# A change to a kernel

A Trainium2 kernel in raw Bass. Each change is traced through the code before it is run; then its result is given, and at the end why.

## The inputs

From the reference program:

~~~python
D_MODEL = 1024
BATCH = 1
SEQ = 256
DEPTH = 2
N_A_LAYERS = DEPTH // 2
N_B_LAYERS = DEPTH - N_A_LAYERS
EPS = 1e-6
NEG_INF = -1e30
GDN_QK_HEADS = 8
GDN_V_HEADS = 16
GDN_HEAD_DIM = 128
GDN_QK_DIM = GDN_QK_HEADS * GDN_HEAD_DIM
GDN_V_DIM = GDN_V_HEADS * GDN_HEAD_DIM
GDN_CONV_DIM = 2 * GDN_QK_DIM + GDN_V_DIM
GDN_IN_DIM = GDN_CONV_DIM + GDN_V_DIM + 2 * GDN_V_HEADS
GDN_CONV_WIDTH = 4
GDN_CHUNK = 64
SWA_Q_HEADS = 16
SWA_KV_HEADS = 4
SWA_GROUP = SWA_Q_HEADS // SWA_KV_HEADS
SWA_HEAD_DIM = 64
SWA_WINDOW = 128
SWA_BLOCK = 128
REL_BUCKETS = 32
REL_MAX_DISTANCE = 128
D_FF = 2816
FFN_CONV_WIDTH = 3
DEPTH_2 = 1
CHUNK = 64
Q_BLOCK = 128
GLA_HEADS = 4
GLA_DK = 128
GLA_DV = 256
GLA_LOWRANK = 16
GLA_GATE_TEMP = 16.0
MLA_HEADS = 8
MLA_Q_LORA = 384
MLA_KV_LORA = 256
MLA_NOPE = 128
MLA_ROPE = 64
MLA_V = 128
ROPE_THETA = 10000.0
D_FF_2 = ((8 * D_MODEL // 3 + 255) // 256) * 256
NORM_EPS = 1e-6
D_IN = sum(IN_SPLITS)
GLA_WIDTH = GLA_HEADS * GLA_DV
def setup_inputs(seed=0):
    out = dict(first_inputs(seed))
    for name, value in second_inputs(seed + 1).items():
        if name != "x":
            out[name + "_2"] = value
    return out
def setup_inputs(seed=0):
    import zlib
    import numpy as np
    out = dict(_drawn_inputs(seed))
    spreads = {}
    factors = {'kv_norm_w': 6.245,
     'b_norm_w': 8.0,
     'b_sinks': 15.092,
     'gla_norm_2': 27.816,
     'q_norm_2': 8.0,
     'kv_norm_2': 8.0,
     'b_gate_2': 8.0,
     'post_mix_norm_2': 3.307,
     'pre_ffn_norm_2': 3.408,
     'post_ffn_norm_2': 49.477,
     'b_a2_2': 3.87}
    for name, (base, spread) in spreads.items():
        noise = np.random.default_rng([zlib.crc32(name.encode()), seed]).standard_normal(out[name].shape)
        drawn = base * np.exp(spread * noise) if base else spread * noise
        out[name] = jnp.asarray(drawn.astype(out[name].dtype))
    for name, factor in factors.items():
        out[name] = (out[name] * factor).astype(out[name].dtype)
    return out
~~~

## The kernel

This version passes the check below. Parts that the changes do not touch are left out, as marked.

~~~python
from contextlib import ExitStack
import numpy as np
import concourse.bass as bass
from concourse import mybir
F32 = mybir.dt.float32
F32R = mybir.dt.float32r
I32 = mybir.dt.int32
ALU = mybir.AluOpType
ACT = mybir.ActivationFunctionType
AX = mybir.AxisListType
P = 128
SEQ, NT = 256, 2
D, KD = 1024, 8
UNIT = 1024
RING = 6
EPS = 1e-6
# ... lines 17 to 20 left out
FF, NF = 2816, 22
AH, AHD = 16, 64
GH, GDV = 4, 256
# ... lines 24 to 30 left out
BASE, _n = {}, 0
for _name, _count in PLAN:
    BASE[_name] = _n
    _n += _count
UNITS = _n
COLS = [("a_norm", 8), ("ffn0_norm", 8), ("kv_norm", 8), ("b_norm", 8), ("ffn1_norm", 8),
        ("pre_mix", 8), ("pre_ffn", 8), ("out_norm", 1), ("gla_norm", 2), ("q_norm", 3),
        ("kv2_norm", 2), ("conv_a", 32 * 4), ("conv0", 44 * 3), ("bias0", 44), ("conv1", 44 * 3),
        ("bias1", 44), ("final_col", 8), ("inv_freq", 1), ("rope_sign", 1), ("chunk_of", 2)]
COL, _n = {}, 0
for _name, _count in COLS:
    COL[_name] = _n
    _n += _count
NCOLS = _n
TABS = [("ident", 128), ("buckets", 384), ("ones", 128), ("tri", 128), ("future", 128),
        ("later", 128), ("chunk_mask", 384)]
TAB, _n = {}, 0
for _name, _count in TABS:
    TAB[_name] = _n
    _n += _count
NTABS = _n
# ... lines 52 to 58 stand in the diff
def build(nc, x, stream, cols, tabs, rows, w_a2, rel_table, positions, out, band_scratch):
    with ExitStack() as ctx:
        def sb(name, shape, dt=F32):
            return ctx.enter_context(nc.sbuf_tensor(name, shape, dt))
        def sem(name):
            return ctx.enter_context(nc.semaphore(name))
        def sems(stage, names):
            return Named(**{n: sem(f"{stage}_{n}") for n in names.split()})
        raw = sb("raw", [P, RING, UNIT])
        whi = sb("whi", [P, RING, UNIT], F32R)
        wlo = sb("wlo", [P, RING, UNIT], F32R)
        xpair = sb("xpair", [P, 16, 2 * SEQ], F32R)
        xhi, xlo = xpair[:, :, 0:SEQ], xpair[:, :, SEQ:2 * SEQ]
        fhi = sb("fhi", [P, 4, SEQ], F32R)
        flo = sb("flo", [P, 4, SEQ], F32R)
        rbc = sb("rbc", [P, SEQ])
        resid = sb("resid", [P, NT, D])
        scr = sb("scr", [P, NT, D])
# ... lines 77 to 81 left out
        stat = sb("stat", [P, 72])
# ... lines 83 to 93 left out
        ps = [ctx.enter_context(nc.psum_tensor(f"bank{b}", [P, 512], F32)) for b in range(6)]
        solve = ctx.enter_context(nc.psum_tensor("solve", [P, 1024], F32))
# ... lines 96 to 102 left out
        ident, ones, tri = tabv("ident"), tabv("ones"), tabv("tri")
        landed = [sem(f"landed{s}") for s in range(RING)]
        hi_ready, lo_ready, unit_done = sem("hi_ready"), sem("lo_ready"), sem("unit_done")
        def load_unit(sp, n):
            if not n.first:
                sp.wait_ge(lo_ready, n.u - RING + 1)
# ... lines 109 to 121 left out
        def refill(act, n):
            k = n if isinstance(n, Named) else unit(n)
            if isinstance(k.u, int) and k.u + RING >= UNITS:
                return
            round_unit(act, Named(u=k.u + RING, q=k.q + 1, s=k.s, first=False))
        def three(out_ap, a_hi, a_lo, b_hi, b_lo, start, stop):
            nc.tensor.matmul(out_ap, a_hi, b_hi, start=start, stop=False)
            nc.tensor.matmul(out_ap, a_hi, b_lo, start=False, stop=False)
            return nc.tensor.matmul(out_ap, a_lo, b_hi, start=False, stop=stop)
# ... lines 131 to 136 left out
        def pairs_still(pe, n, bank, on_the_way=None):
# ... lines 138 to 144 left out
        def weights_still(pe, n, outs, kts, xs, on_the_way=None):
# ... lines 146 to 156 left out
        def tokens_still(pe, n, banks, slots, width, ah, al, first, last, halves_first=False, bank_done=None):
            pe.wait_ge(lo_ready, n.u + 1)
            halves = len(banks[0])
            order = [(t, h) for t in range(NT) for h in range(halves)]
            if halves_first:
                order = [(t, h) for h in range(halves) for t in range(NT)]
            for t, h in order:
                tok = slice(t * P, t * P + P)
                for i, k in enumerate(slots):
                    w0 = (i * halves + h) * width
                    w = slice(w0, w0 + width)
                    mm = three(banks[t][h], ah[:, k, tok], al[:, k, tok], whi[:, n.s, w],
                               wlo[:, n.s, w], first and i == 0, last and i == len(slots) - 1)
                if bank_done and (t, h) != order[-1]:
                    mm.then_inc(bank_done, 1)
            mm.then_inc(unit_done, 1)
        def half_still(pe, n, h, slot, first, last=False):
            pe.wait_ge(lo_ready, n.u + 1)
            w = slice(h * 512, h * 512 + 512)
            for t in range(NT):
                tok = slice(t * P, t * P + P)
                mm = three(ACC[t][h], xhi[:, slot, tok], xlo[:, slot, tok], whi[:, n.s, w], wlo[:, n.s, w], first, last)
            return mm
        def chain(eng, name):
            s, n = sem(name), [0]
            def link(ins, done=None):
                if done is not None:
                    ins.then_inc(done, 1)
# ... lines 185 to 189 left out
        dve_link = chain(nc.vector, "dve_chain")
        act_link = chain(nc.scalar, "act_chain")
        root_tmp = sb("root_tmp", [P, 32])
        def inverse_root(dve, y, w, n, eps, tmp):
            dve_link(dve.tensor_scalar(w, w, 1.0 / n, eps, ALU.mult, ALU.add))
            dve_link(dve.tensor_scalar(y.bitcast(I32), w.bitcast(I32), -0.5, float(0x5F3759DF), ALU.mult, ALU.add))
            for _ in range(3):
                dve_link(dve.tensor_tensor(tmp, y, w, ALU.mult))
                dve_link(dve.scalar_tensor_tensor(tmp, tmp, -0.5, y, ALU.mult, ALU.mult))
                dve_link(dve.scalar_tensor_tensor(y, tmp, 1.5, y, ALU.add, ALU.mult))
        def inverse_root_of_one(dve, y, w, n, eps, tmp, done=None):
            dve_link(dve.tensor_scalar(w, w, -0.5 / n, -0.5 * eps, ALU.mult, ALU.add))
            dve_link(dve.tensor_scalar(y.bitcast(I32), w.bitcast(I32), -0.5,
                                       float(0x5F3759DF - 0x400000 - 0x40000000), ALU.mult, ALU.add))
            for i in range(3):
                dve_link(dve.scalar_tensor_tensor(tmp, w, y, y, ALU.mult, ALU.mult))
                dve_link(dve.scalar_tensor_tensor(y, tmp, 1.5, y, ALU.add, ALU.mult), done if i == 2 else None)
        TURNS = {"a": [("a_norm", 0)], "ffn0": [("ffn0_norm", 0)], "b": [("kv_norm", 0), ("b_norm", 8)],
                 "ffn1": [("ffn1_norm", 0)], "mix": [("pre_mix", 0)],
                 "gla": [("gla_norm", 0)], "mixed": [(None, 0)],
                 "ffn2": [("pre_ffn", 0)]}
        TR = sems("turn", "turned hi lo")
        RAW = {"ffn0": 0, "b": 1, "ffn1": 2, "mix": 3, "ffn2": 4}
        TB, _i, _c = {}, 0, 0
        for _k, _v in TURNS.items():
            _c += 8 * len(_v)
# ... lines 216 to 222 stand in the diff
            for _ in range(n // 4):
                pe.matmul(bank[:], ident, tab[:, 0:512], start=True, stop=True)
            for _ in range(n % 4):
                pe.matmul(bank[:, 0:P], ident, ident, start=True, stop=True)
        def split_of(key, copy=0):
            return lambda k: TB[key].split + 8 * copy + k + 1
        def hi_of(act, key, copy, k):
            name, slot = TURNS[key][copy]
            act.wait_ge(TR.turned, TB[key].turned + k // 2 + 1)
            if copy:
                act.wait_ge(TR.lo, split_of(key, copy - 1)(k | 1))
            act.activation(xhi[:, slot + k, :], turn_bank(key, k // 2)[:, k % 2 * SEQ:k % 2 * SEQ + SEQ],
                           ACT.Copy, scale=weight_of(name, k)).then_inc(TR.hi, 1)
        def lo_of(dve, key, copy, k):
            name, slot = TURNS[key][copy]
            dve.wait_ge(TR.hi, split_of(key, copy)(k | 1))
            dve.scalar_tensor_tensor(xlo[:, slot + k, :], turn_bank(key, k // 2)[:, k % 2 * SEQ:k % 2 * SEQ + SEQ],
                                     weight_of(name, k), xhi[:, slot + k, :].bitcast(F32), ALU.mult,
                                     ALU.subtract).then_inc(TR.lo, 1)
        NORMS = {k: i for i, k in enumerate(["a", "ffn0", "b", "ffn1", "final", "mix", "post_mix",
                                             "ffn2", "post_ffn"])}
        squares, rescaled = sem("squares"), sem("rescaled")
        HALVES = [(t, h, slice(h * 512, h * 512 + 512)) for t in range(NT) for h in range(2)]
        BANKS = [(t, h, slice(h * 512, h * 512 + 512)) for h in range(2) for t in range(NT)]
        RS = sems("resid", "bank added weighted root bcast copied shrunk finished")
        def root_of(key):
            b = 8 * NORMS[key]
            return stat[:, b + 4:b + 6]
        def square(act, key, i, src, junk):
            c = 8 * NORMS[key] + i
            act.activation(junk, src, ACT.Square, accum_out=stat[:, c:c + 1]).then_inc(squares, 1)
        def root_dve(dve, key, pad, done=None, first=None):
            b, n = 8 * NORMS[key], NORMS[key]
            y, w, tmp = root_of(key), pad[:, 0:2], pad[:, 2:4]
            dve.wait_ge(squares, 4 * n + 4)
            for t in range(NT):
                ins = dve.tensor_scalar(w[:, t:t + 1], stat[:, b + t:b + t + 1], stat[:, b + 2 + t:b + 3 + t],
                                        -0.5 / D, ALU.add, ALU.mult)
            dve_link(ins)
            if first is not None:
                for t in range(NT):
                    c = root_of(first)[:, t:t + 1]
                    ins = dve.tensor_scalar(w[:, t:t + 1], w[:, t:t + 1], c, c, ALU.mult, ALU.mult)
                dve_link(ins)
            dve_link(dve.tensor_scalar(w, w, -0.5 * EPS, None, ALU.add))
            dve_link(dve.tensor_scalar(y.bitcast(I32), w.bitcast(I32), -0.5,
                                       float(0x5F3759DF - 0x400000 - 0x40000000), ALU.mult, ALU.add))
            for i in range(3):
                for t in range(NT):
                    c = y[:, t:t + 1]
                    ins = dve.scalar_tensor_tensor(tmp[:, t:t + 1], w[:, t:t + 1], c, c, ALU.mult, ALU.mult)
                dve_link(ins)
                for t in range(NT):
                    c = y[:, t:t + 1]
                    ins = dve.scalar_tensor_tensor(c, tmp[:, t:t + 1], 1.5, c, ALU.add, ALU.mult)
                dve_link(ins, done if i == 2 else None)
        def raw_act(act, key, norm, last, junk=scr, beside=None):
            def square_of(n):
                t, h, cols = BANKS[n]
                act.wait_ge(RS.added, 4 * RAW[key] + n + 1)
                square(act, norm, n, resid[:, t, cols], junk[:, t, cols])
            square_of(0)
            square_of(1)
            for k in range(4):
                hi_of(act, key, 0, k)
            square_of(2)
            if key != "ffn2":
                refill(act, last - 1)
            if beside:
                beside()
            for k in (4, 5):
                hi_of(act, key, 0, k)
            square_of(3)
            for k in (6, 7):
                hi_of(act, key, 0, k)
            refill(act, last)
        def copy_root(act, key, bank):
            act.wait_ge(RS.bcast, RAW[key] + 1)
            act.activation(rbc[:], bank, ACT.Copy).then_inc(RS.copied, 1)
        def raw_dve(dve, key, last_unit):
            for n, (t, h, cols) in enumerate(BANKS):
                if n < 3:
                    dve.wait_ge(RS.bank, 3 * RAW[key] + n + 1)
                else:
                    for k in range(4):
                        lo_of(dve, key, 0, k)
                    dve.wait_ge(unit_done, last_unit + 1)
                dve.tensor_tensor(resid[:, t, cols], resid[:, t, cols], ACC[t][h], ALU.add).then_inc(RS.added, 1)
            for k in range(4, KD):
                lo_of(dve, key, 0, k)
        def turn_pair(pe, key, pair):
            pe.wait_ge(RS.added, 4 * RAW[key] + (4 if pair > 1 else 2))
            for k in (2 * pair, 2 * pair + 1):
                for t in range(NT):
# ... lines 317 to 322 stand in the diff
                    turn_pair(pe, next_key, 0)
                    turn_pair(pe, next_key, 1)
                tok = slice(t * P, t * P + P)
                for n, slot in zip(units, slots):
                    pe.wait_ge(lo_ready, n.u + 1)
                    mm = three(ACC[t][h], ah[:, slot, tok], al[:, slot, tok], whi[:, n.s, cols], wlo[:, n.s, cols],
                               False, n is units[1])
                    if i == 3:
                        mm.then_inc(unit_done, 1)
# ... lines 332 to 342 stand in the diff
                pe.wait_ge(TR.lo, split_of(key)(k))
                for n, o in zip(units, outs):
                    pe.wait_ge(lo_ready, n.u + 1)
                    w = slice(k * P, k * P + P)
                    if key == "b":
                        mm = three(o, whi[:, n.s, w], wlo[:, n.s, w], xhi[:, k, :], xlo[:, k, :], k == 0, k == KD - 1)
                    else:
                        mm = both(o, whi[:, n.s, w], wlo[:, n.s, w], k, k == 0, k == KD - 1)
                    if k == KD - 1:
                        mm.then_inc(unit_done, 1)
        def bcast_root(pe, key, norm, bank):
            pe.wait_ge(RS.root, RAW[key] + 1)
            for t in range(NT):
                mm = pe.matmul(bank[:, t * P:t * P + P], root_of(norm)[:, t:t + 1].broadcast_to([P, P]), ident,
                               start=True, stop=True)
            mm.then_inc(RS.bcast, 1)
        FS = sems("ffn", "low summed scaled first tap conv silu act hi lo")
# ... lines 360 to 362 left out
        def ffn_bank(j, half):
            return ps[4 + j % 2 * 2 + half]
# ... lines 365 to 368 left out
        ACC = [[ps[0][:], ps[1][:]], [ps[2][:], ps[3][:]]]
        def ffn_unit(f, j, i, what):
            b = BASE[f"ffn{f}"]
            if what == "down":
                return unit(b + (3 * j + 6 if j < NF - 5 else 2 * NF + j), 2 * i)
            half = 0 if what == "gate" else 1
            return unit(b + half + (2 * j if j < 2 else 3 * j - 2 if j < NF - 2 else 3 * j - 3 if j == NF - 2 else 3 * j - 4), 2 * i)
        FKEY = ("ffn0", "ffn1", "ffn2")
        def ffn_pe(pe, f, conv, next_key=None):
            s, key, before = FS, FKEY[f], NF * f
            if conv:
                first_gate_read, first_val_read = (s.conv, 2 * before + 1), (s.conv, 2 * before + 2)
            else:
                first_gate_read, first_val_read = (s.silu, before + 1), (s.act, before + 1)
            def up(j, i, on_the_way=None):
                for half, what in enumerate(("gate", "val")):
                    if j == 2:
                        pe.wait_ge(*(first_val_read if half else first_gate_read))
                    elif j > 2 and half == 0:
                        pe.wait_ge(s.act, before + j - 2 + 4 * i + 1)
                    elif j > 2:
                        pe.wait_ge(s.lo, before + j - 2 + 4 * i + 1)
                    pairs_still(pe, ffn_unit(f, j, i, what), ffn_bank(j, half), None if half else on_the_way)
            def down(j, i, first=False):
# ... lines 393 to 400 stand in the diff
            down(0, 0, first=True)
            with pe.Fori(0, 4) as i:
                for j in (3, 4, 5, 6):
                    up(j, i)
                    down(j - 2, i)
            up(19, 0)
            up(20, 0)
            up(21, 0)
            down(17, 0)
            down(18, 0)
            down(19, 0)
            pe.wait_ge(s.lo, before + NF)
            last_two_still(pe, [ffn_unit(f, j, 0, "down") for j in (NF - 2, NF - 1)], [(NF - 2) % 4, (NF - 1) % 4], fhi, flo,
                           BANKS if conv else HALVES, next_key)
        def ffn_act(act, f, conv, beside=None):
            s, before = FS, NF * f
            def low_part(j, i, half, n):
                act.wait_ge(unit_done, n.u + 1)
                if j >= 1:
                    act.wait_ge(s.summed, 2 * (before + j - 1 + 4 * i) + half + 1)
                act.activation(ffn_low[:, half, :], ffn_bank(j, half)[:, SEQ:2 * SEQ], ACT.Copy).then_inc(s.low, 1)
            def first_tap(j, i, half, dst):
# ... lines 423 to 426 left out
                if conv:
                    act.activation(dst[:, j % 2, :], src, ACT.Identity, bias=colv(f"bias{f}", tile + half * NF),
                                   scale=colv(f"conv{f}", 88 + tile + half * NF)).then_inc(s.first, 1)
                else:
                    act.activation(dst[:, j % 2, :], src, ACT.Silu).then_inc(s.silu, 1)
            def high_part(j, i):
                act.wait_ge(s.act, before + j + 4 * i + 1)
                if j >= 4:
                    act.wait_ge(unit_done, ffn_unit(f, j - 4, i, "down").u + 1)
                act.activation(fhi[:, j % 4, :], ffn_product(j), ACT.Copy).then_inc(s.hi, 1)
            def tile_of(j, i):
                gate, val = ffn_unit(f, j, i, "gate"), ffn_unit(f, j, i, "val")
# ... lines 439 to 512 left out
        CV = sems("conv", "root bcast root_copied scaled first conv silu square turned copied_k")
        GT = sems("gate", "copied ba rates absx logs g cum cum_copied masks")
# ... lines 515 to 651 left out
        def conv_first(act, b):
# ... lines 653 to 657 left out
            act.activation(cy[:, b % 2, :], proj_bank(b)[:, 0:SEQ], ACT.Copy,
                           scale=colv("conv_a", 96 + b)).then_inc(CV.first, 1)
# ... lines 660 to 678 left out
        def sum_squares(act, b):
            act.wait_ge(CV.turned, b + 1)
            for t in range(NT):
# ... lines 682 to 684 left out
                act.activation(csq, turn_bank_of(b)[:, t * P:t * P + P], ACT.Square,
                               accum_out=gsc[:, c:c + 1]).then_inc(CV.square, 1)
# ... lines 687 to 706 left out
        def scratch(bank, i, n=16):
            return bank[:, i * 32:i * 32 + n].rearrange("p (t g) -> p t g", t=NT)
        def key_roots(dve):
            w, tmp, rk = (scratch(ps[7], i) for i in (2, 3, 4))
# ... lines 711 to 720 left out
        def query_roots(dve):
            w, tmp = (scratch(ps[4], i) for i in range(2))
# ... lines 723 to 757 left out
        def products(pe, g):
# ... lines 759 to 763 left out
            for t in range(NT):
                tok = slice(t * P, t * P + P)
# ... lines 766 to 784 left out
        def z_pe(pe):
            def z_half(u, t):
                n, k, tok = unit(BASE["z"] + u), u % 4, slice(t * P, t * P + P)
# ... lines 788 to 812 left out
        def z_act(act):
# ... lines 814 to 820 left out
            def diagonals(half, blocks):
                act.wait_ge(DN.m_made, 4 * half + 4)
                ms = slice(16 * half, 16 * half + 16)
                for b in blocks:
                    own = slice(32 * b, 32 * b + 32)
# ... lines 826 to 843 left out
            def silu_z(c, order=(0, 1)):
                for t in order:
                    act.activation(ZS[:, t, c * 512:c * 512 + 512], z_bank(c, t)[:], ACT.Silu,
                                   scale=root_of("a")[:, t:t + 1]).then_inc(DN.z_silu, 1)
# ... lines 848 to 1149 left out
        def delta_dve(dve):
# ... lines 1151 to 1190 left out
            def gate(g):
# ... lines 1192 to 1199 left out
            def split(g):
# ... lines 1201 to 1245 left out
        PARTS = (slice(0, P), slice(P, 384))
# ... lines 1247 to 1251 left out
        SW = sems("swa", "bias rows cleared copied copied_v")
# ... lines 1253 to 1266 left out
        def swa_pe(pe):
            two_still(pe, "b", [unit(BASE["kv"] + b) for b in range(2)], [ps[b][:, 0:SEQ] for b in range(2)])
            for t in range(NT):
                if t:
                    pe.wait_ge(RS.copied, RAW["b"] + 1)
                for k in range(KD):
                    if t == 0 and k == 2:
                        bcast_root(pe, "b", "b", ps[3])
                    n, w, tok = unit(BASE["kv"] + 2 + k // 4), slice(k % 4 * SEQ, k % 4 * SEQ + SEQ), slice(t * P, t * P + P)
# ... lines 1276 to 1313 left out
            def wo_half(k, t):
                n, tok = unit(BASE["wo"] + k), slice(t * P, t * P + P)
# ... lines 1316 to 1338 left out
        def swa_act(act):
# ... lines 1340 to 1342 left out
            for t in range(NT):
                act.wait_ge(unit_done, BASE["kv"] + 4)
                act.activation(VN[:, t].rearrange("p g c -> p (g c)"), ps[2 + t][:, 0:SEQ], ACT.Copy,
                               scale=root_of("b")[:, t:t + 1]).then_inc(SW.copied_v, 1)
# ... lines 1347 to 1359 left out
            def split(b):
# ... lines 1361 to 1379 left out
        def swa_dve(dve):
# ... lines 1381 to 1390 left out
            def maxima(b):
# ... lines 1392 to 1394 left out
                for r in range(2):
                    for t, own in enumerate((slice(0, P + 1), slice(P + 1, 386))):
                        j = 2 * b + r
                        ins = dve.tensor_tensor_reduce(SP[b % 2][:, r, own], ps[4 + r][:, own],
                                                       bias_[:, j, t:t + (P + 1, SEQ + 1)[t]], 1.0, BIG, ALU.add, ALU.min,
                                                       accum_out=att(0, AH)[:, j, t:t + 1])
                ins.then_inc(AT.maxed, 1)
            def normalise(b):
                own = slice(2 * b, 2 * b + 2)
# ... lines 1404 to 1412 left out
            def split(b):
# ... lines 1414 to 1444 left out
        row_post, _t = carve(14336, D)
# ... lines 1446 to 1451 left out
        junk, _t = carve(0, NT, D)
        junk2, _t = carve(_t, NT, D)
        LS = [carve(12288 + 384 * i, 384)[0] for i in range(2)]
        LP, _t = carve(12288 + 768, 384)
        DC = att_stat[:, 0:16]
        OSQ, CSQ = att_stat[:, 32:48], att_stat[:, 64:72]
        CHUNKS = ("gk0", "gv0", "gv1", "gg0", "gg1", "gates0", "gates1", "gates2", "gates3")
        def block2_pe(pe):
# ... lines 1460 to 1511 left out
            for c, name in enumerate(CHUNKS):
                pair = (c + 1) % 2 * 2
# ... lines 1514 to 1572 left out
            def values(h):
                pe.wait_ge(AT.pt_copied, 8 + h + 1)
                if h >= 2:
                    pe.wait_ge(AT.lo, 8 + h - 1)
                o, own = ps[6 + h % 2], slice(h * P, h * P + P)
                pe.matmul(o[:, 0:SEQ], VM[:, 0, own], LP[:, 0:SEQ], start=True, stop=False)
                pe.matmul(o[:, P:SEQ], VM[:, 1, own], LP[:, SEQ:384], start=False, stop=True).then_inc(AT.outs, 1)
            def weights_turn(h):
# ... lines 1581 to 1585 left out
                mm.then_inc(AT.turned, 1)
            def turn_mixed(half):
                pe.wait_ge(MX.mixed, 2 * half + 2)
                for pair in (2 * half, 2 * half + 1):
# ... lines 1590 to 1593 left out
                    mm.then_inc(TR.turned, 1)
            pe.wait_ge(MX.up_copied, 4)
            for n in range(11):
# ... lines 1597 to 1599 left out
                elif n < 10:
                    pe.wait_ge(MX.ya_used, 4)
                    pe.wait_ge(AT.lo, 8 + n - 7)
                    tokens_still(pe, unit(BASE["omla"] + n - 8), ACC, [n], 512, xhi, xlo, n == 8, False)
                else:
                    pe.wait_ge(AT.lo, 8 + 3)
                    half_still(pe, unit(BASE["omla"] + 2), 0, 8 + 2, False)
                for lag, stage in ((0, scores), (2, weights_turn), (3, values)):
                    if 0 <= n - lag < MH:
                        stage(n - lag)
            for k in range(3, KD):
                pe.wait_ge(AT.lo, 8 + k + 1)
                mm = half_still(pe, unit(BASE["omla"] + k), 0, 8 + k, False, k == KD - 1)
            mm.then_inc(MX.omla_half, 1)
            for k in range(2, KD):
# ... lines 1615 to 1631 stand in the diff
                act.wait_ge(unit_done, last + 1)
                act.activation(dst, bank, func, scale=scale).then_inc(done, 1)
            def weighted_square(n):
                t, h, cols = BANKS[n]
                act.wait_ge(RS.weighted, n + 1)
                square(act, "mix", n, scr[:, t, cols], junk2[:, t, cols])
            raw_act(act, "mix", "final", BASE["cq"] - 1, junk, lambda: weighted_square(0))
            for n in (1, 2, 3):
                weighted_square(n)
            act.dma_start(W_A2[0:16, :], w_a2).then_inc(MX.w_a2, 16)
            r = root_of("mix")
            for k in range(3):
                refill(act, BASE["cq"] + k)
            act.wait_ge(RS.root, RAW["mix"] + 1)
# ... lines 1646 to 1656 left out
            for i, (src, width) in enumerate(((CQ, QL), (CKV, KVL))):
                for t in range(NT):
                    act.activation(LX[:, t, 0:width], src[:, t, :], ACT.Square,
                                   accum_out=CSQ[:, 2 * i + t:2 * i + t + 1]).then_inc(MX.c_squares, 1)
# ... lines 1661 to 1665 left out
            def chunk(c):
                name = CHUNKS[c]
                last = BASE[name[:-1]] + int(name[-1]) * 4 + 3
# ... lines 1669 to 1681 left out
            act.activation(DC, ps[7][:, 0:16], ACT.Exp, scale=1.0 / 16.0).then_inc(MX.decays, 1)
            chunk(1)
            for t, h, cols in BANKS:
                act.activation(resid[:, t, cols], scr[:, t, cols], ACT.Copy,
                               scale=root_of("final")[:, t:t + 1]).then_inc(rescaled, 1)
# ... lines 1687 to 1691 left out
            for n, (bank, name, ks, slot) in enumerate(((4, "q_norm", (0, 1), 8), (5, "q_norm", (2,), 10),
                                                        (6, "kv2_norm", (0, 1), 11))):
                act.wait_ge(MX.c_turned, n + 1)
                for i, k in enumerate(ks):
                    act.activation(xhi[:, slot + i, :], ps[bank][:, i * SEQ:i * SEQ + SEQ], ACT.Copy,
                                   scale=colv(name, k)).then_inc(MX.c_hi, 1)
            chunk(4)
            def squares_of(t):
                act.wait_ge(MX.o, t + 1)
                for h in range(GH):
                    own = slice(h * GDV, h * GDV + GDV)
                    ins = act.activation(OG[:, t, own], ps[4 + h // 2][:, h % 2 * GDV:h % 2 * GDV + GDV], ACT.Square,
                                         accum_out=OSQ[:, t * GH + h:t * GH + h + 1])
# ... lines 1705 to 1734 left out
            def exps(h):
                act.wait_ge(AT.maxed, 8 + h + 1)
                for t in range(NT):
                    own = LS[h % 2][:, PARTS[t]]
                    ins = act.activation(own, own, ACT.Exp, scale=-1.0, bias=att(0, MH)[:, h, t:t + 1], accum_out=att(1, MH)[:, h, t:t + 1])
                ins.then_inc(AT.exps, 1)
            def split(h):
                act.wait_ge(AT.outs, 8 + h + 1)
                act.activation(xhi[:, 8 + h, :], ps[6 + h % 2][:, 0:SEQ], ACT.Copy).then_inc(AT.hi, 1)
            def pt_copy(h):
                act.wait_ge(AT.turned, 8 + h + 1)
                if h:
                    act.wait_ge(AT.outs, 8 + h)
                act.activation(LP, ps[5][:, 0:384], ACT.Copy).then_inc(AT.pt_copied, 1)
            for n in range(11):
                if n < 10:
                    refill(act, BASE["ogla"] + n)
                if n == 0:
                    act.wait_ge(MX.keys_turned, 1)
                    act.dma_start(row_post, rows["post_mix"].broadcast_to([P, D])).then_inc(MX.row_post, 16)
                    act.dma_start(row_ffn, rows["post_ffn"].broadcast_to([P, D])).then_inc(MX.row_ffn, 16)
                for lag, stage in ((2, pt_copy), (3, split), (0, exps)):
                    if 0 <= n - lag < MH:
                        stage(n - lag)
            for k in range(2, KD):
                refill(act, BASE["omla"] + k)
                if k == 5:
                    for i in range(4):
# ... lines 1763 to 1777 stand in the diff
                if n < 3:
                    act.wait_ge(RS.bank, 3 * RAW["ffn2"] + 4 + n)
                else:
                    act.wait_ge(unit_done, UNITS)
                square(act, "post_ffn", n, ACC[t][h], junk[:, t, cols])
            act.wait_ge(RS.root, RAW["ffn2"] + 2)
            for t, h, cols in HALVES[:2]:
                act.activation(scr[:, t, cols], ACC[t][h], ACT.Copy, scale=root_of("post_ffn")[:, t:t + 1]).then_inc(RS.shrunk, 1)
        def block2_dve(dve):
            raw_dve(dve, "mix", BASE["cq"] - 1)
            root_dve(dve, "final", ps[7])
            root_dve(dve, "mix", ps[7], first="final")
            dve.tensor_tensor(root_of("mix"), root_of("mix"), root_of("final"), ALU.mult).then_inc(RS.root, 1)
            dve.wait_ge(RS.copied, RAW["mix"] + 1)
            dve.wait_ge(unit_done, BASE["x"] + 1)
            dve.tensor_tensor(XB, ps[4][:, 0:SEQ], rbc[:], ALU.mult).then_inc(MX.fed, 1)
            for h in range(GH):
                dve.wait_ge(unit_done, BASE["gq"] + h + 1)
# ... lines 1796 to 1803 left out
            dve.scalar_tensor_tensor(LA, LA, 0.0, LT, ALU.min, ALU.subtract).then_inc(MX.la, 1)
# ... lines 1805 to 1825 left out
            for bank, name, ks, slot in ((4, "q_norm", (0, 1), 8), (5, "q_norm", (2,), 10), (6, "kv2_norm", (0, 1), 11)):
                n += len(ks)
                dve.wait_ge(MX.c_hi, n)
                for i, k in enumerate(ks):
                    dve.scalar_tensor_tensor(xlo[:, slot + i, :], ps[bank][:, i * SEQ:i * SEQ + SEQ], colv(name, k),
                                             xhi[:, slot + i, :].bitcast(F32), ALU.mult, ALU.subtract).then_inc(MX.c_lo, 1)
# ... lines 1832 to 1855 left out
            def gated(t):
                y, w, tmp = OSQ[:, 8 + t * GH:8 + t * GH + GH], ps[7][:, 0:GH], ps[7][:, GH:2 * GH]
# ... lines 1858 to 1866 left out
                for h in range(GH):
                    own = slice(h * GDV, h * GDV + GDV)
# ... lines 1869 to 1871 left out
            def rotated(i):
                dve.wait_ge(unit_done, BASE["uq"] + i + 1)
                src = ps[4 + i][:].rearrange("p (a b) -> p a b", a=2)
                own = slice(2 * i, 2 * i + 2)
# ... lines 1876 to 1902 left out
            dve.tensor_tensor(QP, QP, part, ALU.subtract).then_inc(MX.roped, 1)
            mask = tabv("chunk_mask")
            def maxima(h):
                dve.wait_ge(AT.scores, 8 + h + 1)
                if h >= 2:
                    dve.wait_ge(AT.turned, 8 + h - 1)
# ... lines 1909 to 1922 left out
            def split(h):
                dve.wait_ge(AT.hi, 8 + h + 1)
                dve.tensor_tensor(xlo[:, 8 + h, :], ps[6 + h % 2][:, 0:SEQ], xhi[:, 8 + h, :].bitcast(F32),
                                  ALU.subtract).then_inc(AT.lo, 1)
            for n in range(11):
                if n == 7:
                    dve.wait_ge(MX.sigmoid, 1)
                    for i, (t, h, cols) in enumerate(HALVES):
                        if i < 3:
                            dve.wait_ge(MX.ogla_bank, i + 1)
                        else:
                            dve.wait_ge(unit_done, BASE["ogla"] + KD)
                        dve.tensor_tensor(GA[:, t, cols], GA[:, t, cols], ACC[t][h], ALU.mult).then_inc(MX.ya_used, 1)
                for lag, stage in ((0, maxima), (1, normalise), (3, split)):
                    if 0 <= n - lag < MH:
                        stage(n - lag)
            dve.wait_ge(MX.sigmoid, 3)
            for half in range(2):
                if half == 0:
                    dve.wait_ge(MX.omla_half, 1)
                else:
                    dve.wait_ge(unit_done, BASE["omla"] + KD)
                cols = slice(half * 512, half * 512 + 512)
                for t in range(NT):
                    ins = dve.tensor_tensor(ACC[t][half], ACC[t][half], GB[:, t, cols], ALU.mult)
                dve_link(ins)
                dve.wait_ge(MX.ya_used, 4)
                for t in range(NT):
                    dve.tensor_tensor(GA[:, t, cols], GA[:, t, cols], ACC[t][half], ALU.add).then_inc(MX.mixed, 1)
# ... lines 1952 to 1975 stand in the diff
            base = 8 * NORMS["post_ffn"]
            def in_place(n):
                t, h, cols = HALVES[n]
                dve.wait_ge(squares, 4 * NORMS["post_ffn"] + n + 1)
                dve_link(dve.tensor_tensor(ACC[t][h], ACC[t][h], row_ffn[:, cols], ALU.mult))
            def first_half(t):
                dve.wait_ge(squares, 4 * NORMS["post_ffn"] + 2 * t + 1)
                dve_link(dve.tensor_scalar(ps[4][:, t:t + 1], stat[:, base + 2 * t:base + 2 * t + 1], -0.5 / D, -0.5 * EPS,
                                           ALU.mult, ALU.add))
            def root_of_rows(t):
                y, w, tmp = stat[:, base + 4 + t:base + 5 + t], ps[4][:, t:t + 1], ps[4][:, 2 + t:3 + t]
                dve.wait_ge(squares, 4 * NORMS["post_ffn"] + 2 * t + 2)
                dve_link(dve.scalar_tensor_tensor(w, stat[:, base + 2 * t + 1:base + 2 * t + 2], -0.5 / D, w, ALU.mult, ALU.add))
                dve_link(dve.tensor_scalar(y.bitcast(I32), w.bitcast(I32), -0.5,
                                           float(0x5F3759DF - 0x400000 - 0x40000000), ALU.mult, ALU.add))
                for i in range(3):
# ... lines 1992 to 1995 left out
                    else:
                        ins.then_inc(RS.root, 1)
# ... lines 1998 to 2010 left out
        IN = sems("in", "tabs ident a_norm cols small pos rel x0 x1 x1_rest band_ps band band_out sin warm rel_row angle")
# ... lines 2012 to 2016 left out
        def load_start(sp):
            sp.dma_start(resid[:, 0, :], x[0:P, :]).then_inc(IN.x0, 16)
            sp.dma_start(resid[:, 1, H0], x[P:SEQ, H0]).then_inc(IN.x1, 16)
            sp.dma_start(raw[:, 0, 0:BA], stream[0][:, 0:BA]).then_inc(landed[0], 16)
            sp.dma_start(resid[:, 1, H1], x[P:SEQ, H1]).then_inc(IN.x1_rest, 16)
# ... lines 2022 to 2078 left out
        def start_dve(dve):
# ... lines 2080 to 2085 left out
            for n, cols_ in ((0, H0), (2, H1)):
                dve.tensor_tensor_reduce(scr[:, 0, cols_], resid[:, 0, cols_], resid[:, 0, cols_], 1.0, 0.0, ALU.mult, ALU.add,
                                         accum_out=stat[:, n:n + 1]).then_inc(squares, 1)
# ... lines 2089 to 2122 left out
        def _(sp):
# ... lines 2124 to 2137 left out
        def _(pool):
            ahead = BASE["cq"] + RING - 2
            own = ahead // RING
# ... lines 2141 to 2166 left out
        def _(act):
# ... lines 2168 to 2185 left out
        def _(pe):
# ... lines 2187 to 2195 left out
        def _(dve):
# ... lines 2197 to 2213 left out
def t5_buckets(dist):
    n = np.maximum(dist, 0)
    nf = np.maximum(n, 1).astype(np.float32)
    scale = np.float32(np.log(128 / 16))
# ... lines 2218 to 2240 left out
def ffn_units(up_gate, up_val, down):
    g, v, d = still(up_gate), still(up_val), moving(down, 1, D)
    order = [g[0], v[0], g[1], v[1], g[2], v[2], d[0]]
# ... lines 2244 to 2246 left out
def lay_out(a):
# ... lines 2248 to 2252 left out
    w2 = f["w_in_2"][0]
# ... lines 2254 to 2296 left out
    cols = np.concatenate([c[name].astype(np.float32) for name, _ in COLS], 1)
# ... lines 2298 to 2318 left out
~~~

## The check

Each version is built for the chip and then run in the instruction-level simulator with its race detector on. The run must end, and the outputs must be finite and agree with the reference within bounds. A version can fail by a data race, a semaphore race, a deadlock, NaN or inf, wrong values, a read of memory that it has not written, or a refusal by the build. The simulator fills memory that was never written with NaN and refuses most reads of bytes that still belong to an earlier tile.

## Change 1, to the kernel above

~~~diff
--- before.py
+++ after.py
@@ -52,7 +52,7 @@
 class Named(dict):
     def __getattr__(self, name):
         return self[name]
-WARM, POST_WAIT = 3, 28
+WARM = 3
 def unit(k, i=0):
     return Named(u=k + RING * i, q=k // RING + i, s=k % RING,
                            first=isinstance(i, int) and k + RING * i < RING)
@@ -216,7 +216,7 @@
             TB[_k] = Named(turned=4 * _i + 4 * (_i > 0), split=_c - 8 * len(_v), done=_c)
             _i += 1
         def turn_bank(key, pair):
-            return ps[pair if key == "gla" else (6, 7, 0, 2)[pair] if key in ("ffn0", "ffn1", "ffn2") else (6, 7, 4, 5)[pair] if key in RAW else 4 + pair]
+            return ps[pair if key == "gla" else (6, 7, 0, 1)[pair] if key == "ffn2" else (6, 7, 0, 2)[pair] if key in ("ffn0", "ffn1") else (6, 7, 4, 5)[pair] if key in RAW else 4 + pair]
         def weight_of(name, k):
             return 1.0 if name is None else colv(name, k % 2 if name == "gla_norm" else k)
         def keep_clock(pe, bank, n):
@@ -317,6 +317,56 @@
                     c = k % 2 * SEQ + t * P
                     mm = pe.transpose(turn_bank(key, pair)[:, c:c + P], resid[:, t, k * P:k * P + P], ident)
             mm.then_inc(TR.turned, 1)
+        def half_turn(pe, t, pair):
+            pe.wait_ge(RS.added, 4 * RAW["ffn2"] + 2 * t + (2 if pair > 1 else 1))
+            for k in (2 * pair, 2 * pair + 1):
+                c = k % 2 * SEQ + t * P
+                mm = pe.transpose(turn_bank("ffn2", pair)[:, c:c + P], resid[:, t, k * P:k * P + P], ident)
+            mm.then_inc(TR.turned, 1)
+        def half_of_turned(t, k):
+            c = k % 2 * SEQ + t * P
+            return turn_bank("ffn2", k // 2)[:, c:c + P]
+        def half_hi(act, t, k):
+            act.wait_ge(TR.turned, TB["ffn2"].turned + 4 * t + k // 2 + 1)
+            act.activation(xhi[:, k, t * P:t * P + P], half_of_turned(t, k), ACT.Copy, scale=weight_of("pre_ffn", k)).then_inc(TR.hi, 1)
+        def half_lo(dve, t, k):
+            own = slice(t * P, t * P + P)
+            dve.wait_ge(TR.hi, TB["ffn2"].split + 8 * t + k + 1)
+            dve.scalar_tensor_tensor(xlo[:, k, own], half_of_turned(t, k), weight_of("pre_ffn", k), xhi[:, k, own].bitcast(F32),
+                                     ALU.mult, ALU.subtract).then_inc(TR.lo, 1)
+        def half_both(pe, n, bank, t, k):
+            pe.wait_ge(TR.lo, TB["ffn2"].split + 8 * t + k + 1)
+            pe.wait_ge(lo_ready, n.u + 1)
+            w, own, last = slice(k * P, k * P + P), slice(t * P, t * P + P), t == 1 and k == KD - 1
+            pe.matmul(bank[:].rearrange("p (c t x) -> p c t x", c=2, t=NT)[:, :, t, :], whi[:, n.s, w],
+                      xpair[:, k, :].rearrange("p (c t x) -> p c t x", c=2, t=NT)[:, :, t, :], start=t == 0 and k == 0, stop=False)
+            return pe.matmul(bank[:, own], wlo[:, n.s, w], xhi[:, k, own], start=False, stop=last)
+        def halves_still(pe, units, outs):
+            for k in range(KD):
+                for n, o in zip(units, outs):
+                    half_both(pe, n, o, 0, k)
+            for _ in range(6):
+                pe.matmul(ps[1][:, 0:P], ident, ident, start=True, stop=True)
+            half_turn(pe, 1, 0)
+            half_turn(pe, 1, 1)
+            for k in range(KD):
+                if k == 2:
+                    half_turn(pe, 1, 2)
+                    half_turn(pe, 1, 3)
+                for n, o in zip(units, outs):
+                    mm = half_both(pe, n, o, 1, k)
+                    if k == KD - 1:
+                        mm.then_inc(unit_done, 1)
+        def half_root_dve(dve, key, t, pad):
+            b, y, w, tmp = 8 * NORMS[key], root_of(key)[:, t:t + 1], pad[:, 0:1], pad[:, 1:2]
+            dve.wait_ge(squares, 4 * NORMS[key] + 2 * t + 2)
+            dve_link(dve.tensor_scalar(w, stat[:, b + t:b + t + 1], stat[:, b + 2 + t:b + 3 + t], -0.5 / D, ALU.add, ALU.mult))
+            dve_link(dve.tensor_scalar(w, w, -0.5 * EPS, None, ALU.add))
+            dve_link(dve.tensor_scalar(y.bitcast(I32), w.bitcast(I32), -0.5,
+                                       float(0x5F3759DF - 0x400000 - 0x40000000), ALU.mult, ALU.add))
+            for _ in range(3):
+                dve_link(dve.scalar_tensor_tensor(tmp, w, y, y, ALU.mult, ALU.mult))
+                dve_link(dve.scalar_tensor_tensor(y, tmp, 1.5, y, ALU.add, ALU.mult))
         def last_two_still(pe, units, slots, ah, al, order=BANKS, next_key=None):
             for i, (t, h, cols) in enumerate(order):
                 if i == 3 and next_key:
@@ -332,11 +382,7 @@
                 if i < 3:
                     mm.then_inc(RS.bank, 1)
         def two_still(pe, key, units, outs):
-            if key == "ffn2":
-                turn_pair(pe, key, 0)
-                turn_pair(pe, key, 1)
-            else:
-                pe.wait_ge(RS.added, 4 * RAW[key] + 3)
+            pe.wait_ge(RS.added, 4 * RAW[key] + 3)
             for k in range(KD):
                 if k in (2, 3):
                     turn_pair(pe, key, k)
@@ -393,8 +439,11 @@
                 pe.wait_ge(s.lo, before + j + 4 * i + 1)
                 p = j % 4
                 tokens_still(pe, ffn_unit(f, j, i, "down"), ACC, [0], 512, fhi[:, p:p + 1, :], flo[:, p:p + 1, :], first, False)
-            two_still(pe, key, [ffn_unit(f, 0, 0, what) for what in ("gate", "val")],
-                      [ffn_bank(0, 0), ffn_bank(0, 1)])
+            first_tile = [ffn_unit(f, 0, 0, what) for what in ("gate", "val")], [ffn_bank(0, 0), ffn_bank(0, 1)]
+            if key == "ffn2":
+                halves_still(pe, *first_tile)
+            else:
+                two_still(pe, key, *first_tile)
             up(1, 0, lambda: bcast_root(pe, key, key, ps[1]))
             up(2, 0)
             pe.wait_ge(RS.copied, RAW[key] + 1)
@@ -1615,17 +1664,33 @@
                 half_still(pe, unit(BASE["omla"] + k), 1, 8 + k, False, k == KD - 1).then_inc(unit_done, 1)
                 if k == 5:
                     turn_mixed(0)
-            for k in range(4):
+            def w2(k, t, h):
+                n, tok, w = unit(BASE["w2"] + k), slice(t * P, t * P + P), slice(h * 512, h * 512 + 512)
+                pe.wait_ge(lo_ready, n.u + 1)
                 pe.wait_ge(TR.lo, split_of("mixed")(k))
-                half_still(pe, unit(BASE["w2"] + k), 0, k, k == 0)
+                return three(ACC[t][h], xhi[:, k, tok], xlo[:, k, tok], whi[:, n.s, w], wlo[:, n.s, w], k == 0, k == KD - 1)
+            for k, t in ((0, 0), (0, 1), (1, 0), (1, 1), (2, 0), (3, 0)):
+                w2(k, t, 0)
             turn_mixed(1)
-            for k in range(4):
-                half_still(pe, unit(BASE["w2"] + k), 1, k, k == 0).then_inc(unit_done, 1)
+            w2(0, 0, 1)
+            w2(0, 1, 1).then_inc(unit_done, 1)
+            w2(1, 0, 1)
+            w2(1, 1, 1).then_inc(unit_done, 1)
+            for k in (2, 3):
+                w2(k, 0, 1)
             for k in range(4, KD):
-                pe.wait_ge(TR.lo, split_of("mixed")(k))
-                tokens_still(pe, unit(BASE["w2"] + k), ACC, [k], 512, xhi, xlo, False, k == KD - 1,
-                             k == KD - 1, RS.bank if k == KD - 1 else None)
-            keep_clock(pe, ps[7], POST_WAIT)
+                for h in range(2):
+                    mm = w2(k, 0, h)
+                    if k == KD - 1:
+                        mm.then_inc(RS.bank, 1)
+            for k in range(2, KD):
+                mm = w2(k, 1, 0)
+                if k == KD - 1:
+                    mm.then_inc(RS.bank, 1)
+                w2(k, 1, 1).then_inc(unit_done, 1)
+                if k in (5, 6):
+                    half_turn(pe, 0, 2 * k - 10)
+                    half_turn(pe, 0, 2 * k - 9)
             ffn_pe(pe, 2, False)
         def block2_act(act):
             def copy(last, dst, bank, func=ACT.Copy, scale=1.0, done=MX.copied):
@@ -1763,15 +1828,39 @@
                         hi_of(act, "mixed", 0, i)
             for i in range(4, KD):
                 hi_of(act, "mixed", 0, i)
-            for k in range(KD - 1):
-                refill(act, BASE["w2"] + k)
-            for n, (t, h, cols) in enumerate(BANKS):
+            def mixed_square(n):
+                t, h, cols = HALVES[n]
                 if n < 3:
                     act.wait_ge(RS.bank, 3 * RAW["ffn2"] + n + 1)
                 else:
                     act.wait_ge(unit_done, BASE["ffn2"])
-                square(act, "post_mix", n, ACC[t][h], junk[:, t, cols])
-            raw_act(act, "ffn2", "ffn2", BASE["ffn2"] - 1)
+                b, c = 8 * NORMS["post_mix"], 2 * h + t
+                act.activation(junk[:, t, cols], ACC[t][h], ACT.Square, accum_out=stat[:, b + c:b + c + 1]).then_inc(squares, 1)
+            def added_square(n):
+                t, h, cols = HALVES[n]
+                act.wait_ge(RS.added, 4 * RAW["ffn2"] + n + 1)
+                b, c = 8 * NORMS["ffn2"], 2 * h + t
+                act.activation(scr[:, t, cols], resid[:, t, cols], ACT.Square, accum_out=stat[:, b + c:b + c + 1]).then_inc(squares, 1)
+            refill(act, BASE["w2"])
+            refill(act, BASE["w2"] + 1)
+            mixed_square(0)
+            mixed_square(1)
+            for k in (2, 3, 4):
+                refill(act, BASE["w2"] + k)
+            for k in range(KD):
+                half_hi(act, 0, k)
+                if k == 5:
+                    mixed_square(2)
+            mixed_square(3)
+            refill(act, BASE["w2"] + 5)
+            added_square(0)
+            added_square(1)
+            for k in range(KD):
+                half_hi(act, 1, k)
+            added_square(2)
+            added_square(3)
+            for k in (6, 7):
+                refill(act, BASE["w2"] + k)
             copy_root(act, "ffn2", ps[1][:, 0:SEQ])
             ffn_act(act, 2, False)
             for n, (t, h, cols) in enumerate(HALVES):
@@ -1952,24 +2041,28 @@
                 for k in range(4 * half, 4 * half + 4):
                     lo_of(dve, "mixed", 0, k)
             dve.wait_ge(MX.row_post, 16)
-            def weighted(key, n, row, order):
-                t, h, cols = order[n]
-                dve.wait_ge(squares, 4 * NORMS[key] + n + 1)
-                dve_link(dve.tensor_tensor(scr[:, t, cols], ACC[t][h], row[:, cols], ALU.mult))
-            def add_scaled(n, key, order, done):
-                t, h, cols = order[n]
+            def weighted(n):
+                t, h, cols = HALVES[n]
+                dve.wait_ge(squares, 4 * NORMS["post_mix"] + n + 1)
+                dve_link(dve.tensor_tensor(ACC[t][h], ACC[t][h], row_post[:, cols], ALU.mult))
+            def add_scaled(n):
+                t, h, cols = HALVES[n]
                 x = resid[:, t, cols]
-                dve.scalar_tensor_tensor(x, scr[:, t, cols], root_of(key)[:, t:t + 1], x, ALU.mult, ALU.add).then_inc(done, 1)
-            for n in range(3):
-                weighted("post_mix", n, row_post, BANKS)
-            root_dve(dve, "post_mix", ps[6])
-            add_scaled(0, "post_mix", BANKS, RS.added)
-            add_scaled(1, "post_mix", BANKS, RS.added)
-            weighted("post_mix", 3, row_post, BANKS)
-            add_scaled(2, "post_mix", BANKS, RS.added)
-            add_scaled(3, "post_mix", BANKS, RS.added)
+                dve.scalar_tensor_tensor(x, ACC[t][h], root_of("post_mix")[:, t:t + 1], x, ALU.mult, ALU.add).then_inc(RS.added, 1)
+            weighted(0)
+            half_root_dve(dve, "post_mix", 0, ps[4])
+            add_scaled(0)
+            weighted(1)
+            add_scaled(1)
             for k in range(KD):
-                lo_of(dve, "ffn2", 0, k)
+                half_lo(dve, 0, k)
+            weighted(2)
+            half_root_dve(dve, "post_mix", 1, ps[0])
+            add_scaled(2)
+            weighted(3)
+            add_scaled(3)
+            for k in range(KD):
+                half_lo(dve, 1, k)
             root_dve(dve, "ffn2", ps[1], RS.root)
             ffn_dve(dve, 2, False)
             dve.wait_ge(MX.row_ffn, 16)
~~~

### Trace

1. The hunks in order.
 - `POST_WAIT` goes; `WARM` stays.
 - `turn_bank` for "ffn2" becomes banks 6, 7, 0, 1 (pair 3 was bank 2).
 - New helpers: `half_turn`, `half_of_turned`, `half_hi`, `half_lo`, `half_both`, `halves_still`, `half_root_dve`. Among others they touch ps[0], ps[1], ps[4..7], xhi/xlo slots 0–7, TR.turned, TR.hi, TR.lo, RS.added, squares, lo_ready, unit_done.
 - `two_still` loses its "ffn2" branch; `ffn_pe` calls `halves_still` for ffn2.
 - `block2_pe`: w2 is reordered token half by token half; RS.bank, unit_done and the transposes move; `keep_clock` goes.
 - `block2_act`: refills, squares and `half_hi` are interleaved.
 - `block2_dve`: post-mix weighting is done in place in ACC, with a root per token half.

2. Ring and unit_done. Do eight w2 units fit six slots when units 2 and 3 are held? Units 0 and 1 finish at `w2(0, 1, 1)` and `w2(1, 1, 1)`, before k=4. Units 6 and 7 reuse their slots through `refill(act, BASE["w2"])` and `BASE["w2"] + 1`, which ACT issues before `mixed_square(0)`. Units 2..7 are then exactly six. In the t=1 loop each unit k=2..7 increments unit_done after its last reader `w2(k,1,1)`, so there are eight increments in unit order. ACT's refills are 0,1 / 2,3,4 / 5 / 6,7, eight in all. Closed.

3. Can PE, ACT and DVE wait in a cycle?
 - `w2(7,0,0)` and `w2(7,0,1)` bring RS.bank to base+1 and base+2, so `mixed_square(0)` and `(1)` run and squares reaches 26.
 - DVE runs `weighted(0)` (25), the root (`4 * 6 + 2`), and `add_scaled(0)`. At k=5 PE waits for RS.added base+1; at k=6 for base+2, which follows `weighted(1)`.
 - ACT's refills 2, 3, 4 need units up to w2+4, done before k=5.
 - `mixed_square(2)` sits after `half_hi(0,5)`; it needs `w2(7,1,0)`, which follows the k=6 transposes. `mixed_square(3)` needs the last unit_done.
 - The second half follows: squares 28, `add_scaled(2)`, `half_turn(1,0)` at base+3, `half_turn(1,2)` at base+4.
 No cycle.

4. Counts. TR.turned takes 4 + 4 increments; `half_hi` waits base + 4t + pair + 1. TR.hi and TR.lo take 16 each, with waits base + 8t + k + 1. "ffn2" is the last key, so no later base shifts. The square columns are `2 * h + t`, and the roots read `b + t` and `b + 2 + t`. They agree.

5. Is xhi/xlo overwritten while w2 still reads it? `half_hi(0,k)` writes columns 0–127 after a transpose that PE issues after every t=0 w2 matmul. The remaining w2 matmuls read columns 128–255. The Trainium skill's TensorE page says matmuls complete in program order, and a transpose is a matmul. For t=1 the transposes follow all of w2. Closed.

6. Accumulation in ps[4] and ps[5]. `start=t == 0 and k == 0` clears the bits of the whole bank once. The t=0 output covers columns 0–127 and 256–383. The t=1 columns still have clear bits, so k=0 there overwrites and later k adds. The second matmul adds into `bank[:, own]`, the c=0 columns. The six filler matmuls go to ps[1], not to these banks. Closed.

7. Reuse of banks 0 and 1 by the transposes. `half_turn(0,2)` and `(0,3)` wait for RS.added base+2, after `add_scaled(0)` and `add_scaled(1)` read ps[0] and ps[1]. The pad ps[0] of the second root overwrites columns 0–1 only after all `half_lo(0,k)`. The fillers in ps[1] follow the PE wait for TR.lo of k=7. `half_turn(1,2)` waits for `add_scaled(3)`, after the pad. Bank 4 as the first pad was the "mixed" pair 0 bank, whose ACT reads end before the matching `lo_of`. Closed.

8. Do ACT and DVE share one bank while splitting a transposed pair? Pair 0 puts k=0 and k=1 of t=0 into bank 6, at columns 0–127 and 256–383.
 - ACT runs `half_hi(0,0)`, increments TR.hi to split+1, and goes straight to `half_hi(0,1)`. Its wait is `TB["ffn2"].turned + 4 * t + k // 2 + 1`, the same value as for k=0, so it is already met.
 - DVE in `half_lo(0,0)` waits `TB["ffn2"].split + 8 * t + k + 1`, that is split+1.
 - So DVE reads bank 6 for k=0 as ACT reads bank 6 for k=1. No increment of ACT's k=1 is awaited, and ACT awaits no TR.lo.

9. Is there another edge that orders those two reads? The replaced `lo_of` waits `split_of(key, copy)(k | 1)`, split+2 for k=0, which puts both ACT reads of the bank before the first DVE read. `hi_of` for a second copy waits `split_of(key, copy - 1)(k | 1)` on TR.lo, though that copy writes another slot of xhi; its role is to keep the bank to one engine. Neither edge exists in `half_hi` or `half_lo`.

 For k=0 DVE may be delayed by its own earlier work, `add_scaled(1)`. That only shifts time and orders nothing. For pair 2, `half_hi(0,4)` and `half_hi(0,5)` read bank 0 back to back. `half_lo(0,4)` needs only TR.hi split+5, so it is free to run beside `half_hi(0,5)`. The t=1 half repeats this on banks 6, 7, 0 and 1.

10. Do two reads count? The Trainium skill's PSUM page says that any two engines on one bank and quadrant at once raise `PSUM_COLLISION`, ScalarE read with VectorE read included, also at disjoint columns, and colliding reads return wrong data. Both instructions span all 128 partitions, so all quadrants meet. The hazard is real.

11. The other places. `weighted(n)` waits for the square of its own bank before writing it, so ACT has left the bank. `mixed_square(2)` reads ps[2] while DVE reads banks 6, 7 and 0, and PE by then writes ps[3]. Operands: `half_root_dve` has at most one PSUM tensor input per instruction, and the in-place products pair PSUM with SBUF. Both legal.

12. Weighing. Counts, ring, accumulation and buffer reuse close. What stays open is the unordered pair `half_hi(t, k+1)` / `half_lo(t, k)` for even k, on one PSUM bank, left by a wait of k+1 where the pair's second half is needed. No count stalls, and no bytes are overwritten early. The forecast is a bank conflict between ACT and DVE, first on bank 6 or a following pair's bank in the first token half.

Verdict before the run: it fails with a data race (chance of passing: 13 in 100).

### Result

The version failed with a data race.

~~~text
PsumBankConflict: PSUM bank conflict (core 0): DVE READ(solve) and the earlier Activation READ(solve) both use PSUM bank 6, partitions 0-31, and nothing orders them: the earlier instruction is Activation instruction #1110 and engine DVE is only synchronized with Activation instructions through #1109.
Prior Instruction I-2911 : ACT Activation wait:S[turn_turned]>=33 out=[dt.float32r@xpair_set+512:[[8192, 128], [1, 128]]] in=[dt.float32@solve_set+256:[[1024, 128], [1, 128]], 0, dt.float32@col_set+49:[[556, 128], [1, 1]], 0] func=ActivationFunctionType.Copy  update:S[turn_hi]++1
Current Instruction I-12089 : DVE TensorScalarPtr wait:S[turn_hi]>=65 out=[dt.float32r@xpair_set+256:[[8192, 128], [1, 128]]] in=[dt.float32@solve_set:[[1024, 128], [1, 128]], dt.float32@col_set+48:[[556, 128], [1, 1]], dt.float32@xpair_set:[[8192, 128], [1, 128]]] op0=AluOpType.mult reverse0=False op1=AluOpType.subtract reverse1=False apply_transpose=False is_tensor_scalar_addr=False is_scalar_tensor_tensor=True is_tensor_tensor_scan=False negate_second_output=False  update:S[turn_lo]++1
~~~

## Trying a fix

Step 8 found this. The `turn_hi` base is 64: `half_lo(0,0)` waits for 65, while Activation #1110, `half_hi(0,1)`, gives 66 and reads `solve_set+256` on bank 6. A repair must await the pair's odd half; inside `half_lo`, one wait covers every pair of both token halves.

~~~diff
--- before.py
+++ after.py
@@ -332,5 +332,5 @@
         def half_lo(dve, t, k):
             own = slice(t * P, t * P + P)
-            dve.wait_ge(TR.hi, TB["ffn2"].split + 8 * t + k + 1)
+            dve.wait_ge(TR.hi, TB["ffn2"].split + 8 * t + (k | 1) + 1)
             dve.scalar_tensor_tensor(xlo[:, k, own], half_of_turned(t, k), weight_of("pre_ffn", k), xhi[:, k, own].bitcast(F32),
                                      ALU.mult, ALU.subtract).then_inc(TR.lo, 1)
~~~

Each even `half_lo` now follows both ACT reads of its bank, as `lo_of` does. ACT needs no TR.lo between the two halves of a pair, and both are transposed by one `half_turn`, so no cycle appears. `mixed_square(2)` after `half_hi(0, 5)` does not split a pair. Counts and space stay as they were. The remaining risk is a second fault behind this one, in the left-out refill or FFN lines. Chance of passing: 84 in 100.

The patched version passed the check.

The check's pass confirms that awaiting the pair's odd copy removes the conflict in both token halves; the patched version was not run on a chip. The patch cures the fault. DVE's read of an even `k` can no longer overlap ACT's read of the odd one, an overlap that the shared bank forbids anyway. The finer token halves stay. A repair need not await the odd copy, though: an odd `half_hi` that awaits the even `half_lo` of its pair through `TR.lo` would also order the two reads. That wait was not tried.

## Why change 1 failed

The Trainium skill's PSUM page supplies the rule: two engines must not use one bank and quadrant at once, even for reads at disjoint columns. Before the change `lo_of` kept it for ffn2 with `split_of(key, copy)(k | 1)`. On a chip it would matter wherever the two reads overlap in time: that page gives an error and mostly wrong data. The overlap itself is not run on one.

The trace in hindsight. The forecast was right, for the real cause. Steps 8, 9 and 10 decided it and hold. Steps 2 and 3 lean on the rest of `load_unit`, of which only the first wait is printed, and on the waits of `round_unit`, which are left out. The patched version changes one wait and passes, so under the checker no second fault showed in the ring order, the reuse of banks 0 and 1, the accumulation or the operands of steps 2 to 7 and 11.

To carry over. When the work of two engines on a shared PSUM bank is rewritten at finer grain, check that every access of one engine to a bank and quadrant, reads included, is ordered before or after every access of the other to it, not just that the slice being consumed is ready.
